# A change to a kernel

A Trainium2 kernel in raw Bass. Each change is traced through the code before it is run; then its result is given, and at the end why.

## The inputs

From the reference program:

~~~python
D_MODEL = 1024
BATCH = 1
SEQ = 256
DEPTH = 2
CHUNK = 64
Q_BLOCK = 128
MLA_HEADS = 8
MLA_Q_LORA = 384
MLA_KV_LORA = 256
MLA_NOPE_DIM = 64
MLA_ROPE_DIM = 32
MLA_V_DIM = 64
ROPE_THETA = 10000.0
SWA_Q_HEADS = 8
SWA_KV_HEADS = 2
SWA_HEAD_DIM = 64
SWA_WINDOW = 128
SWA_WINDOW_CHUNKS = SWA_WINDOW // CHUNK
DENSE_FF = 2816
N_EXPERTS = 8
TOP_K = 2
EXPERT_FF = 3584
N_DENSE = (DEPTH + 1) // 2
N_MOE = DEPTH // 2
N_BRANCHES = 2
RMS_EPS = 1e-6
NEG_INF = -1e30
IN_SIZES = (
    MLA_Q_LORA,
    MLA_KV_LORA,
    MLA_ROPE_DIM,
    SWA_Q_HEADS * SWA_HEAD_DIM,
    SWA_KV_HEADS * SWA_HEAD_DIM,
    SWA_KV_HEADS * SWA_HEAD_DIM,
    N_BRANCHES * D_MODEL,
)
IN_COLS = sum(IN_SIZES)
IN_OFFSETS = [int(v) for v in np.cumsum(IN_SIZES)[:-1]]
kernel_name = "hybrid_mla_swa_sink_moe_streaming"
_drawn_inputs = setup_inputs
def setup_inputs(seed: int = 0) -> dict:
    key = jax.random.key(seed)
    ks = jax.random.split(key, 32)
    f32 = jnp.float32
    def nrm(k, shape, fan_in):
        return jax.random.normal(k, shape, f32) * (fan_in ** -0.5)
    def gain(k, shape):
        return 1.0 + 0.1 * jax.random.normal(k, shape, f32)
    return {
        "x": jax.random.normal(ks[0], (BATCH, SEQ, D_MODEL), f32),
        "g_attn_norm": gain(ks[1], (DEPTH, D_MODEL)),
        "w_in": nrm(ks[2], (DEPTH, D_MODEL, IN_COLS), D_MODEL),
        "b_gate": 0.1 * jax.random.normal(ks[3], (DEPTH, N_BRANCHES * D_MODEL), f32),
        "g_q_norm": gain(ks[4], (DEPTH, MLA_Q_LORA)),
        "w_q_up": nrm(ks[5], (DEPTH, MLA_Q_LORA, MLA_HEADS * (MLA_NOPE_DIM + MLA_ROPE_DIM)), MLA_Q_LORA),
        "g_kv_norm": gain(ks[6], (DEPTH, MLA_KV_LORA)),
        "w_kv_up": nrm(ks[7], (DEPTH, MLA_KV_LORA, MLA_HEADS * (MLA_NOPE_DIM + MLA_V_DIM)), MLA_KV_LORA),
        "sinks": jax.random.normal(ks[8], (DEPTH, SWA_Q_HEADS), f32),
        "w_br_mla": nrm(ks[9], (DEPTH, MLA_HEADS * MLA_V_DIM, D_MODEL), MLA_HEADS * MLA_V_DIM),
        "w_br_swa": nrm(ks[10], (DEPTH, SWA_Q_HEADS * SWA_HEAD_DIM, D_MODEL), SWA_Q_HEADS * SWA_HEAD_DIM),
        "w_out": nrm(ks[11], (DEPTH, D_MODEL, D_MODEL), D_MODEL),
        "g_ffn_norm": gain(ks[12], (DEPTH, D_MODEL)),
        "dense_w_gate": nrm(ks[13], (N_DENSE, D_MODEL, DENSE_FF), D_MODEL),
        "dense_w_up": nrm(ks[14], (N_DENSE, D_MODEL, DENSE_FF), D_MODEL),
        "dense_w_down": nrm(ks[15], (N_DENSE, DENSE_FF, D_MODEL), DENSE_FF),
        "w_router": nrm(ks[16], (N_MOE, D_MODEL, N_EXPERTS), D_MODEL),
        "moe_w_gate": nrm(ks[17], (N_MOE, N_EXPERTS, D_MODEL, EXPERT_FF), D_MODEL),
        "moe_w_up": nrm(ks[18], (N_MOE, N_EXPERTS, D_MODEL, EXPERT_FF), D_MODEL),
        "moe_w_down": nrm(ks[19], (N_MOE, N_EXPERTS, EXPERT_FF, D_MODEL), EXPERT_FF),
        "g_final": gain(ks[20], (D_MODEL,)),
    }
def setup_inputs(seed=0):
    import zlib
    import numpy as np
    out = dict(_drawn_inputs(seed))
    spreads = {}
    factors = {'g_q_norm': 3.485, 'sinks': 2.873}
    for name, (base, spread) in spreads.items():
        noise = np.random.default_rng([zlib.crc32(name.encode()), seed]).standard_normal(out[name].shape)
        drawn = base * np.exp(spread * noise) if base else spread * noise
        out[name] = __import__('jax').numpy.asarray(drawn.astype(out[name].dtype))
    for name, factor in factors.items():
        out[name] = (out[name] * factor).astype(out[name].dtype)
    return out
~~~

## The kernel

This version passes the check below. Parts that the changes do not touch are left out, as marked.

~~~python
from contextlib import ExitStack
import concourse.bass as bass
from concourse import mybir
F32 = mybir.dt.float32
F32R = mybir.dt.float32r
I32 = mybir.dt.int32
ALU = mybir.AluOpType
ACT = mybir.ActivationFunctionType
AX = mybir.AxisListType.X
P = 128
D = 1024
SEQ = 256
NB = SEQ // P
KD = D // P
DEPTH = 2
# ... lines 16 to 24 left out
NE = 8
# ... lines 26 to 37 left out
UNIT = 2048
HALVED = 2
R = 6
S = 3
N = 512
# ... lines 43 to 47 left out
EU = 6 * EG
# ... lines 49 to 53 left out
K_IDENT = K_DIST + SEQ
# ... lines 55 to 58 left out
K_ALL = K_KEY + NE
SMALL = P // 2
QUARTER = P // 4
WIDE = 3 * QUARTER
SMALL_AT = (0, 2, 5, 7)
# ... lines 64 to 73 stand in the diff
for kind in range(2):
    for b in range(NB):
# ... lines 76 to 80 left out
LAST = [max(f for f, x in enumerate(FILLS) if x[:2] == (kind, b)) for kind in range(2) for b in range(NB)]
MLA_FILLS = sum(x[0] == 0 for x in FILLS)
EXPS = [sum(len(x[2]) for x in FILLS[:f + 1]) for f in range(NF)]
AUG = QK + NB
# ... lines 85 to 91 stand in the diff
        units.append((w[k0 * P:(k0 + kt) * P, c0:c0 + n].rearrange("(k p) n -> p k n", p=P), kt, n))
    for l in range(DEPTH):
# ... lines 94 to 130 left out
    UM = len(units)
    assert UM == at[1, "ffn"]
    with ExitStack() as ctx:
        used = [(nc.sbuf_base + 31) // 32 * 32]
        def place(name, shape, dt, offset=None):
            size = 4
            for s in shape[1:]:
                size *= s
            if offset is None:
                offset = used[0]
                used[0] += (size + 31) // 32 * 32
            assert offset + size <= nc.sbuf_usable_end, (name, offset + size)
            return nc.alloc_sbuf_tensor_at(name, shape, dt, offset=offset)
        def sem(name):
            return ctx.enter_context(nc.semaphore(name))
        o_raw = used[0]
        raw = place("raw", [P, R, UNIT], F32)
        o_w = used[0]
        parts = place("parts", [P, S, 2, UNIT], F32R)
        whi, wlo = parts[:, :, 0, :], parts[:, :, 1, :]
        xs = place("xs", [P, NB, D], F32)
# ... lines 152 to 181 left out
        cwT = place("cwT", [P, SEQ], F32, o_o + 7168)
        gout = place("gout", [P, NB, D], F32, o_xn)
        gfin = place("gfin", [P, D], F32, o_g + 8192)
        xT = place("xT", [P, KD + KD * SEQ], F32, o_g)
# ... lines 186 to 192 stand in the diff
        av_again = place("av_again", [P, 2, N], F32, o_qT + 4096)
        pairs = [place(f"pair{i}", [P, 2, UNIT], F32, o) for i, o in enumerate(
            [o_raw + 8 * UNIT * i for i in range(R // 2)] + [o_o + 8192, o_qT, o_h, o_g] + [o_w + 8 * UNIT * i for i in range(S)])]
        o_bg = used[0]
        bg = place("bg", [P, 2, N], F32)
        oe = place("oe", [P, D], F32, o_bg)
        o_sx = used[0]
# ... lines 200 to 222 left out
        rank = place("rank", [P, NB, NE], F32, o_sx + 1088)
# ... lines 224 to 226 left out
        psum8 = place("psum8", [P, NB], F32, o_sx + 1312)
        comb = place("comb", [P, NB, NE], F32, o_sx + 1344)
        pos = place("pos", [P, NB, NE], F32, o_sx + 1408)
        most = place("most", [P, 1], F32, o_sx + 1472)
# ... lines 231 to 249 stand in the diff
        past = place("past", [P, NB, AGAIN, NE], F32, o_sx + 3744)
        comb_again = place("comb_again", [P, NB, AGAIN, NE], F32, o_sx + 3872)
        pick = place("pick", [P, NB, P], F32)
        cw = place("cw", [P, NB, P], F32)
        A = [ctx.enter_context(nc.psum_tensor(f"A{i}", [P, N], F32)) for i in range(4)]
        T = [ctx.enter_context(nc.psum_tensor(f"T{i}", [P, N], F32)) for i in range(2)]
        DN = [ctx.enter_context(nc.psum_tensor(f"DN{i}", [P, N], F32)) for i in range(2)]
        TB = T + DN
        ident = cst[:, K_IDENT:K_IDENT + P]
        before = cst[:, K_BEFORE:K_BEFORE + P]
        LOW, QK_PAIR, H_PAIR, G_PAIR, W_PAIR = (R // 2 + i for i in range(5))
        raw_landed = [sem(f"raw_landed{i}") for i in range(R)]
        pair_landed = raw_landed[::2] + [sem(f"pair_landed{i}") for i in range(LOW, len(pairs))]
        EARLY_PAIRS = [LOW, QK_PAIR, H_PAIR] + list(range(W_PAIR, W_PAIR + S))
        hi_done = sem("hi_done")
        lo_done = sem("lo_done")
        unit_used = sem("unit_used")
        const_landed = pair_landed[LOW]
        gain_landed = sem("gain_landed")
        last_landed = sem("last_landed")
        LAST_UNIT = UM + NE * EU - 1
        x_landed = sem("x_landed")
        turned_landed = pair_landed[W_PAIR:W_PAIR + 3]
        first_landed = pair_landed[QK_PAIR:QK_PAIR + HALVED]
        first_hi, first_lo = sem("first_hi"), sem("first_lo")
        sink_landed = sem("sink_landed")
        rows_landed = sem("rows_landed")
        router_landed = sem("router_landed")
        gfin_landed = sem("gfin_landed")
        bg_landed = [sem(f"bg_landed{i}") for i in range(2)]
        out_landed = sem("out_landed")
        ones_set = sem("ones_set")
        act_own = sem("act_own")
        dve_own = sem("dve_own")
        def layered(name):
            return [sem(f"{name}{l}") for l in range(DEPTH)]
        norm_root, norm_inv = sem("norm_root"), sem("norm_inv")
        NORM_AT = {0: 1, 2: 2, 1: 3, 3: 4, 4: 6}
        rows_ready = sem("rows_ready")
        norm_T, norm_hi, norm_lo = sem("norm_T"), sem("norm_hi"), sem("norm_lo")
# ... lines 290 to 306 left out
        x_added = layered("x_added")
        silu_done, ff_ready = layered("silu_done"), layered("ff_ready")
        ff_T, ff_hi, ff_lo = layered("ff_T"), layered("ff_hi"), layered("ff_lo")
        down_done = sem("down_done")
        wr_gained, half_out = sem("wr_gained"), sem("half_out")
        turned_out = sem("turned_out")
        logits_done = sem("logits_done")
        mask_ready, counted = sem("mask_ready"), sem("counted")
        lmax_ready, lexp_done = sem("lmax_ready"), sem("lexp_done")
        routed, selected, comb_ready = sem("routed"), sem("selected"), sem("comb_ready")
        picked, gathered = sem("picked"), sem("gathered")
# ... lines 318 to 335 stand in the diff
        LAST_ROUND = len(FIRST_PAIRS)
        PAIRS = NE * EU // 2
# ... lines 338 to 343 left out
        def place_loads():
            order = list(FIRST_PAIRS)
            held = {}
# ... lines 347 to 354 stand in the diff
                placed[g] = (pair, held.get(pair), loads[pair])
                held[pair] = g
            return placed, loads, held[G_PAIR]
        PLACED, LOADS, LAST_IN_G = place_loads()
# ... lines 359 to 386 left out
        def split_hi(act, u, e=None):
            n = UNIT if u >= UM else units[u][1] * units[u][2]
            act.wait_ge(landed_at(u), raw_there(u, e))
            if u >= S:
                act.wait_ge(unit_used, u - S + 1 + times(e, EU))
            nc.scalar.activation(split_slot(u)[0][:, :n], raw_of(u)[:, :n], ACT.Copy).then_inc(hi_done, 1)
# ... lines 393 to 422 left out
        def qk_target(i):
            if i < 4:
# ... lines 425 to 430 stand in the diff
        QB = T + A[:2] + T + DN
        QT_ORDER = [0, 1, 4, 5, 2, 3, 6, 7]
        OUT = [DN, A[2:]]
        COUNTS = [A[2]] + DN
        def is_small(e):
            return e in SMALL_AT
        def slots_of(e):
            return SMALL if is_small(e) else WIDE
# ... lines 439 to 454 left out
        def _(sp):
# ... lines 456 to 461 left out
            def load(u, src, kt, n, e=None):
                if u >= UM:
                    sp.wait_ge(lo_done, u - R + 1 - NE * EU + times(e, EU))
# ... lines 465 to 468 left out
            def load_pair(g, src):
                pair, held, _ = PLACED[g]
                if held is not None:
                    sp.wait_ge(unit_used, used_by(held))
                elif pair < LOW:
                    sp.wait_ge(lo_done, last_in(pair) + 1)
# ... lines 475 to 483 left out
                else:
                    sp.wait_ge(unit_used, max(u for u in range(UM) if u % S == pair - W_PAIR) + 1)
                if g < PAIRS - 1:
                    sp.dma_start(pairs[pair][:].rearrange("p w n -> p (w n)"), src).then_inc(pair_landed[pair], 16)
# ... lines 488 to 563 left out
        def _(act):
            own = [0]
            def done(ins):
                own[0] += 1
                ins.then_inc(act_own, 1)
                return own[0]
# ... lines 570 to 802 left out
            def small_sums(e, j, u):
                act.wait_ge(unit_used, u + (2 if e < NE - 1 else 3))
                nc.scalar.activation(halves[:SMALL, 0, :], A[j % 2][SMALL:, :], ACT.Copy).then_inc(small_out, 1)
                act.wait_ge(folded, EG * e + j + 1)
                nc.scalar.activation(one_sg[:SMALL], one_sg[:SMALL], ACT.Silu).then_inc(silu_done[1], 1)
# ... lines 808 to 810 left out
                nc.scalar.activation(halves[:SMALL, 1, :], A[2 + j % 2][SMALL:, :], ACT.Copy).then_inc(small_out, 1)
            def wide_sums(e, j, u):
                gate, up = A[j % 2], A[2 + j % 2]
                act.wait_ge(unit_used, u + 3)
                nc.scalar.activation(pT[QUARTER:2 * QUARTER, 0, :], gate[3 * QUARTER:, :], ACT.Copy).then_inc(wide_out, 1)
# ... lines 816 to 818 left out
                nc.scalar.activation(pT[2 * QUARTER:WIDE, 1, :], up[:QUARTER, :], ACT.Copy).then_inc(wide_out, 1)
                act.wait_ge(folded, EG * e + j + 1)
                nc.scalar.activation(one_sg[:WIDE], one_sg[:WIDE], ACT.Silu).then_inc(silu_done[1], 1)
                nc.scalar.activation(pT[:QUARTER, 1, :], up[3 * QUARTER:, :], ACT.Copy).then_inc(wide_out, 1)
                nc.scalar.activation(pT[QUARTER:2 * QUARTER, 1, :], up[QUARTER:2 * QUARTER, :], ACT.Copy
                                     ).then_inc(wide_out, 1)
            def expert(e):
# ... lines 826 to 836 stand in the diff
                        nc.scalar.activation(aTf[:, (j - 1) % 2, :, :w], narrow(turned_bank(j), w), ACT.Copy
                                             ).then_inc(ff_hi[1], 1)
                    if j < EG and is_small(e):
# ... lines 840 to 852 stand in the diff
                    nc.scalar.activation(oe[:, 0:N], DN[0][:], ACT.Copy).then_inc(oe_act, 1)
                    return
                act.wait_ge(unit_used, UM + (e + 1) * EU)
                if is_small(e):
                    if e:
                        act.wait_ge(oe_dve, e)
                    nc.scalar.activation(halves[:SMALL, 0, :], DN[0][SMALL:, :], ACT.Copy).then_inc(small_out, 1)
                    nc.scalar.activation(halves[:SMALL, 1, :], DN[1][SMALL:, :], ACT.Copy).then_inc(oe_act, 1)
                else:
# ... lines 862 to 864 left out
                    nc.scalar.activation(pT[2 * QUARTER:WIDE, 1, :], DN[1][:QUARTER, :], ACT.Copy).then_inc(wide_out, 1)
                    nc.scalar.activation(oe[:QUARTER, N:], DN[1][3 * QUARTER:, :], ACT.Copy).then_inc(wide_out, 1)
                    nc.scalar.activation(oe[QUARTER:2 * QUARTER, N:], DN[1][QUARTER:2 * QUARTER, :], ACT.Copy
                                         ).then_inc(oe_act, 1)
            def expert_again(base, n, e):
                ahead = Lead(act, split_hi, base, base + EU, e)
                ahead.next += S
                for j in range(EG + 1):
                    u = base + group_at(j)
                    ahead.to(u + (5 if j < EG else 2))
                    if j:
                        act.wait_ge(ff_T[1], EG * n + j + e * EG)
                        nc.scalar.activation(aTh[:, (j - 1) % 2], turned_bank(j)[:].rearrange("p (k t) -> p k t", k=4),
                                             ACT.Copy).then_inc(ff_hi[1], 1)
                    if j == EG:
                        ahead.to(u + 3)
                    if j < EG:
                        act.wait_ge(unit_used, u + 2 + e * EU)
                        if j >= 2:
# ... lines 884 to 890 stand in the diff
                nc.scalar.activation(oe[:, 0:N], DN[0][:], ACT.Copy).then_inc(oe_act, 1)
            def last_root(again):
# ... lines 893 to 916 left out
            act.wait_ge(routed, 1)
# ... lines 918 to 922 left out
            with act.Else():
                act.wait_ge(unit_used, UM + NE * EU)
                act.wait_ge(x_added[1], X_AGAIN)
# ... lines 926 to 930 left out
                act.wait_ge(x_added[1], X_AGAIN + 4 * AGAIN * NE)
# ... lines 932 to 934 left out
        def _(dve):
            own = [0]
            def done(ins):
                own[0] += 1
                ins.then_inc(dve_own, 1)
                return own[0]
            def settle():
                dve.wait_ge(dve_own, own[0])
# ... lines 943 to 968 left out
            for l in range(DEPTH):
# ... lines 970 to 1166 left out
                if l == 0:
# ... lines 1168 to 1170 left out
                    for j in range(DG + 1):
# ... lines 1172 to 1194 left out
                        for g in {0: [], DG - 1: [], DG: [DG - 1, DG]}.get(j, [j]):
                            if g == DG:
                                lead.to(at[1, "in"] + 1)
                            for i, (b, h, bank) in enumerate(down_order(g)):
                                if i == 3:
                                    dve.wait_ge(unit_used, u0 + down_at(g - 1, DG) + (2 if g < DG else m // SEQ))
# ... lines 1201 to 1203 left out
                                dve.wait_ge(x_added[0], 4 * g)
                                nc.vector.tensor_tensor(c, bank[:], c, ALU.add).then_inc(x_added[0], 1)
                    dve.wait_ge(x_added[0], X_DENSE)
# ... lines 1207 to 1210 left out
            def rank_block(b):
# ... lines 1212 to 1225 left out
                nc.vector.tensor_scalar(mask[:, b], rank[:, b], 2.0, None, ALU.is_lt).then_inc(mask_ready, 1)
            def first_pick(b):
# ... lines 1228 to 1231 left out
                nc.vector.tensor_scalar(pick[:, b], cst[:, K_IOTA + 1:K_IOTA + 1 + P], pos[:, b, 0:1], None,
                                        ALU.is_equal).then_inc(picked, 1)
# ... lines 1234 to 1249 left out
            nc.vector.sem_inc(lmax_ready, 1)
            done(nc.vector.tensor_tensor(outdone[:], key[:].unsqueeze(1).broadcast_to([P, NE, NE]),
                                         key[:].unsqueeze(2).broadcast_to([P, NE, NE]), ALU.is_gt))
            settle()
# ... lines 1254 to 1273 stand in the diff
            settle()
            done(nc.vector.tensor_scalar(flag[:], most[:], 0.5, None, ALU.is_gt))
            settle()
            nc.vector.sem_inc(routed, 1)
            settle()
            nc.vector.tensor_copy(expert_at[:], order[:]).then_inc(routed, 1)
            def combine():
# ... lines 1281 to 1287 left out
                nc.vector.tensor_tensor(comb[:], pe8[:], psum8[:].unsqueeze(2).broadcast_to([P, NB, NE]), ALU.mult
                                        ).then_inc(comb_ready, 1)
            def pick_next(e):
# ... lines 1291 to 1293 left out
                done(nc.vector.tensor_tensor(turn_pos[:], pos[:], is_next[:].unsqueeze(1).broadcast_to([P, NB, NE]),
                                             ALU.mult))
                settle()
# ... lines 1297 to 1305 stand in the diff
                dve.wait_ge(selected, chosen_before + 1)
                for b in range(NB):
                    nc.vector.tensor_scalar(pick[:, b], cst[:, K_IOTA:K_IOTA + P],
                                            posc[:, b:b + 1], None, ALU.is_equal).then_inc(picked, 1)
# ... lines 1310 to 1319 left out
            def weigh_last():
# ... lines 1321 to 1324 left out
                nc.vector.tensor_reduce(posc[:], last_pos[:], AX, ALU.add).then_inc(selected, 1)
                nc.vector.tensor_reduce(combc[:], last_comb[:], AX, ALU.add).then_inc(selected, 1)
                dve.wait_ge(selected, 2)
                slots = cst[:, K_IOTA:K_IOTA + SMALL].unsqueeze(1).broadcast_to([P, 2, SMALL])
                for b in range(NB):
# ... lines 1330 to 1341 stand in the diff
                    k = 4 * i + kk
                    c = G_LAYER + G_FFN + k
# ... lines 1344 to 1346 left out
            def add_spread(b, banks, full, value, added):
                for h in range(2):
                    dve.wait_ge(full, value + h)
                    c = xs[:, b, h * N:(h + 1) * N]
                    nc.vector.tensor_tensor(c, banks[h][:], c, ALU.add).then_inc(added, 1)
# ... lines 1352 to 1363 left out
            def wide_gated(e, j):
# ... lines 1365 to 1367 left out
                nc.vector.tensor_tensor(one_sg[:WIDE], gate[:WIDE, :], pT[:WIDE, 0, :], ALU.add).then_inc(folded, 1)
# ... lines 1369 to 1375 left out
                nc.vector.tensor_tensor(one_av[:WIDE], pT[:WIDE, 1, :], one_sg[:WIDE], ALU.mult
                                        ).then_inc(ff_ready[1], 1)
            def expert(e):
# ... lines 1379 to 1397 stand in the diff
                elif is_small(e):
                    dve.wait_ge(small_out, copies(e, EG))
                    done(nc.vector.tensor_tensor(oe[:SMALL, :N], DN[0][:SMALL, :], halves[:SMALL, 0, :], ALU.add))
                    dve.wait_ge(oe_act, e + 1)
                    nc.vector.tensor_tensor(oe[:SMALL, N:], DN[1][:SMALL, :], halves[:SMALL, 1, :], ALU.add
                                            ).then_inc(oe_dve, 1)
                    dve.wait_ge(oe_dve, e + 1)
                    done(nc.vector.memset(pT[:QUARTER, 0, :], 0.0))
                    settle()
                else:
# ... lines 1408 to 1411 left out
                    nc.vector.tensor_tensor(oe[third, N:], DN[1][third, :], pT[third, 1, :], ALU.add).then_inc(oe_dve, 1)
            def expert_again(base, n, e):
                ahead = Lead(dve, split_lo, base, base + EU, e)
                ahead.next += S
                for j in range(EG + 1):
# ... lines 1417 to 1424 left out
                    if j < EG:
                        ahead.to(u + (7 if j < EG - 1 else 6))
                        dve.wait_ge(unit_used, u + 4 + e * EU)
# ... lines 1428 to 1431 left out
                dve.wait_ge(unit_used, base + EU + e * EU)
                nc.vector.tensor_copy(oe[:, N:], DN[1][:]).then_inc(oe_dve, 1)
# ... lines 1434 to 1436 left out
            def last_adds():
                dve.wait_ge(x_added[1], X_AGAIN)
# ... lines 1439 to 1441 left out
            def add_last(b, h):
# ... lines 1443 to 1447 left out
                else:
                    nc.vector.tensor_tensor(c, A[0][:], c, ALU.add).then_inc(last_added, 1)
# ... lines 1450 to 1485 left out
        def _(pe):
# ... lines 1487 to 1529 left out
            for l in range(DEPTH):
# ... lines 1531 to 1657 left out
                def values(f):
# ... lines 1659 to 1797 left out
            pe.wait_ge(x_added[1], 2)
# ... lines 1799 to 1801 left out
            pe.wait_ge(x_added[1], 3)
# ... lines 1803 to 1807 left out
            pe.wait_ge(x_added[1], 4)
# ... lines 1809 to 1828 left out
            def gather_next(i, e):
                w = slots_of(e)
                pe.wait_ge(picked, NB * (e + 1))
                for kk in range(4):
                    k = 4 * i + kk
                    for b in range(NB):
                        last = nc.tensor.matmul(T[0][:, kk * P:kk * P + w], xn[:, b, k * P:(k + 1) * P], pick[:, b, :w],
                                                start=b == 0, stop=b == NB - 1)
                last.then_inc(gathered, 1)
            def spread(b, banks, full):
# ... lines 1839 to 1844 stand in the diff
            def small_products(e, u, h, bank, border):
                w = there(e, u)
# ... lines 1847 to 1862 left out
            def hold_residual():
                pe.wait_ge(x_added[1], X_AGAIN)
# ... lines 1865 to 1867 left out
            def last_spread():
                for b in range(NB):
                    for h in range(2):
                        i = 2 * b + h
                        if i == 0:
                            pe.wait_ge(oe_act, NE)
                        if i == 1:
                            pe.wait_ge(oe_dve, NE)
# ... lines 1876 to 1925 left out
                        last = product(1, 2, 1, 2, True, True)
                last.then_inc(unit_used, 1)
# ... lines 1928 to 1935 stand in the diff
                    last = nc.tensor.transpose(turned_bank(j)[:, k * w:(k + 1) * w], one_av[:w, k * P:(k + 1) * P],
                                               ident[:w, :w])
                last.then_inc(ff_T[1], 1)
            def turn_weights(count):
                pe.wait_ge(weighed, NB * count)
                for b in range(NB):
                    last = nc.tensor.transpose(T[1][:, b * P:(b + 1) * P], cw[:, b], ident)
# ... lines 1943 to 1950 stand in the diff
                    if j == EG - 1 and i == (0 if is_small(e) else 1):
                        turn_gated(e, EG)
            def small_expert(e):
                for j in range(EG + 1):
                    u = UM + e * EU + group_at(j)
# ... lines 1956 to 1965 stand in the diff
                    if j < EG:
                        if j >= 2:
# ... lines 1968 to 1975 left out
            def last_expert(e):
                for j in range(EG + 1):
                    u = UM + e * EU + group_at(j)
                    if j < EG:
# ... lines 1980 to 1987 stand in the diff
                        turn_weights(1)
                    if j == EG - 1:
# ... lines 1990 to 1995 left out
            def wide_expert(e):
                for j in range(EG + 1):
                    u = UM + e * EU + group_at(j)
                    if j < EG:
                        if j >= 2:
                            pe.wait_ge(silu_done[1], EG * e + j - 1)
# ... lines 2002 to 2010 stand in the diff
                    if j < EG:
                        if j == 0:
# ... lines 2013 to 2019 left out
            def expert_again(base, n, e):
# ... lines 2021 to 2028 left out
                    last.then_inc(unit_used, 1)
                def turn_again(j):
# ... lines 2031 to 2037 stand in the diff
                        last = nc.tensor.transpose(turned_bank(j)[:, k * P:(k + 1) * P], av_again[:, q, k * P:(k + 1) * P],
                                                   ident)
# ... lines 2040 to 2082 left out
            with pe.If(more > 0):
                pe.wait_ge(last_added, 2 * NB)
                with pe.Fori(0, AGAIN * NE) as e:
                    head(NE, e)
                    expert_again(UM + NE * EU, NE, e)
                    pe.wait_ge(oe_act, NE + 1 + e)
                    pe.wait_ge(oe_dve, NE + 1 + e)
                    for b in range(NB):
                        spread(b, DN, oe_full)
                        pe.wait_ge(x_added[1], X_AGAIN + 2 * b + 2 + e * 4)
        @block.gpsimd
        def _(pool):
            pool.wait_ge(x_landed, 16)
            for src, dst in enumerate((qT, kT)):
                pool.dma_start(dst[QK:AUG], mask_rows[:, src:src + 1, :].broadcast_to([NB, HEADS, SEQ])
                               ).then_inc(rows_landed, 16)
# ... lines 2099 to 2140 stand in the diff
_INS = ["x", "w_in", "b_gate", "w_q_up", "w_kv_up", "sinks", "w_br_mla", "w_br_swa", "w_out", "dense_w_gate",
        "dense_w_up", "dense_w_down", "w_router", "moe_w_in", "moe_w_down", "g_final"]
# ... lines 2143 to 2182 left out
def kernel(**inputs):
# ... lines 2184 to 2187 left out
    arrays, args = {}, []
    laid = {"moe_w_in": pairs_of_columns(np.asarray(inputs["moe_w_gate"]), np.asarray(inputs["moe_w_up"])),
            "moe_w_down": pairs_of_rows(np.asarray(inputs["moe_w_down"]))}
    for name in _INS:
        a = laid[name] if name in laid else np.ascontiguousarray(np.asarray(inputs[name]))
        arrays[f"in_{name}"] = a
        args.append(nc.dram_tensor(f"in_{name}", a.shape, F32, kind="ExternalInput").ap())
    arrays["in_x_turned"] = turned_input(inputs["x"], inputs["g_attn_norm"])
    args.append(nc.dram_tensor("in_x_turned", (P, KD + KD * SEQ), F32, kind="ExternalInput").ap())
    arrays["in_gain_columns"] = columns_of_gains(*(inputs[f"g_{n}_norm"] for n in ("attn", "q", "kv", "ffn")))
    args.append(nc.dram_tensor("in_gain_columns", (P, DEPTH * G_LAYER), F32, kind="ExternalInput").ap())
    arrays["shape_constants"] = shape_constants()
    args.append(nc.dram_tensor("shape_constants", (P, K_ALL), F32, kind="ExternalInput").ap())
# ... lines 2201 to 2207 stand in the diff
~~~

## The check

Each version is built for the chip and then run in the instruction-level simulator with its race detector on. The run must end, and the outputs must be finite and agree with the reference within bounds. A version can fail by a data race, a semaphore race, a deadlock, NaN or inf, wrong values, a read of memory that it has not written, or a refusal by the build. The simulator fills memory that was never written with NaN and refuses most reads of bytes that still belong to an earlier tile.

## Change 1, to the kernel above

~~~diff
--- before.py
+++ after.py
@@ -64,10 +64,6 @@
 RANK_AT = (7, 0, 4, 1, 2, 5, 3, 6)
 LAST_RANK = RANK_AT[NE - 1]
 AGAIN = 2
-SHIFT = (NE - len(SMALL_AT)) * (WIDE - SMALL)
-ROWS = (NE - 1) * SMALL + SHIFT
-def first_row(rank):
-    return min(rank * WIDE, rank * SMALL + SHIFT, LAST_RANK * SMALL + SHIFT)
 G_LAYER = KD + KQ + KKV + KD
 G_ATTN, G_Q, G_KV, G_FFN = 0, KD, KD + KQ, KD + KQ + KKV
 FILLS = []
@@ -85,7 +81,7 @@
 QT_FILLS = 8
 def trunk(nc, x, w_in, b_gate, w_q_up, w_kv_up, sinks, w_br_mla, w_br_swa, w_out, dense_w_gate, dense_w_up,
           dense_w_down, w_router, moe_w_in, moe_w_down, g_final, x_turned, gain_columns, consts,
-          mask_rows, out, rows_out):
+          mask_rows, out):
     units = []
     at = {}
     def rows(w, k0, kt, c0, n):
@@ -186,7 +182,6 @@
         xf = place("xf", [P, 2, NB, 4, P], F32, o_o)
         o_qT = used[0]
         qT = place("qT", [P, HEADS, SEQ], F32)
-        back = [place(f"back{b}", [P, 2, D], F32, o) for b, o in enumerate((o_w, o_w + 4 * UNIT))]
         o_kT = used[0]
         kT = place("kT", [P, HEADS, SEQ], F32)
         sg_again = place("sg_again", [P, 2, N], F32, o_qT)
@@ -231,19 +226,16 @@
         flag = place("flag", [P, 1], I32, o_sx + 1504)
         posc = place("posc", [P, NB], F32, o_sx + 1536)
         combc = place("combc", [P, NB], F32, o_sx + 1568)
-        fit, row, turn_pos, row_out, kept, kept_comb, chosen, part = (
-            place(f"slot_{n}", [P, NB, NE], F32, o_sx + 2048 + 64 * i) for i, n in enumerate(
-                ("fit", "row", "turn_pos", "row_out", "kept", "kept_comb", "chosen", "part")))
-        row_sum = place("row_sum", [P, NB], F32, o_sx + 2560)
-        back_w = place("back_w", [P, 2, NB], F32, o_sx + 2592)
+        turn_pos = place("turn_pos", [P, NB, NE], F32, o_sx + 2176)
+        turn_comb = place("turn_comb", [P, NB, NE], F32, o_sx + 2240)
+        next_comb = place("next_comb", [P, 2, NB], F32, o_sx + 2592)
         next_pos = place("next_pos", [P, NB], F32, o_sx + 2624)
         is_next = place("is_next", [P, NE], F32, o_sx + 2688)
-        slot_out = place("slot_out", [P, 2, NB], I32, o_sx + 2656)
         outdone = place("outdone", [P, NE, NE], F32, o_sx + 2720)
         taken = place("taken", [P, NE, NE], F32, o_sx + 2976)
-        key, place_of, small, rank_row, room, is_last, not_last, excess, order, small_row = (
+        key, place_of, small, room, is_last, excess, order = (
             place(f"turn_{n}", [P, NE], F32, o_sx + 3232 + 32 * i) for i, n in enumerate(
-                ("key", "place", "small", "row", "room", "is_last", "not_last", "excess", "order", "small_row")))
+                ("key", "place", "small", "room", "is_last", "excess", "order")))
         expert_at = place("expert_at", [P, NE], I32, o_sx + 3584)
         last_pos = place("last_pos", [P, NB, NE], F32, o_sx + 3616)
         last_comb = place("last_comb", [P, NB, NE], F32, o_sx + 3680)
@@ -318,18 +310,18 @@
         he_hi, he_lo = sem("he_hi"), sem("he_lo")
         cw_T, cw_out = sem("cw_T"), sem("cw_out")
         weighed = sem("weighed")
-        rows_landed_out, weights_known, back_landed = sem("rows_out"), sem("weights_known"), sem("back_landed")
-        pool_own = sem("pool_own")
+        spread_full = sem("spread_full")
         small_out, wide_out, folded = sem("small_out"), sem("wide_out"), sem("folded")
         oe_full, oe_act, oe_dve = sem("oe_full"), sem("oe_act"), sem("oe_dve")
         last_full, last_added, last_squared = sem("last_full"), sem("last_added"), sem("last_squared")
         X_DENSE = 4 + 4 * DG
-        X_AGAIN = 4 + 2 * NB
+        X_AGAIN = 4 + 4 * (NE - 1)
+        def x_before(e):
+            return 4 + 4 * e
         def times(e, per):
             return 0 if e is None else e * per
         def in_main(u):
             return UM <= u < UM + NE * EU
-        BACK_PAIR = W_PAIR
         FREED_W = [W_PAIR + u % S for u in range(UM - S, UM)]
         LATE = 6
         FIRST_PAIRS = [1, 2, QK_PAIR, LOW, G_PAIR, FREED_W[0], 0] + FREED_W[1:] + [H_PAIR]
@@ -347,8 +339,7 @@
             loads = [sum(raw_slot(u) == s for u in range(UM)) for s in range(0, R, 2)] + [int(p in EARLY_PAIRS) for p in range(LOW, len(pairs))]
             placed = {}
             for g in range(PAIRS):
-                pair = next(i for i in order if (g < PAIRS - EU // 2 or i != BACK_PAIR)
-                            and (g < PAIRS - LAST_ROUND or i != G_PAIR))
+                pair = next(i for i in order if g < PAIRS - LAST_ROUND or i != G_PAIR)
                 order.remove(pair)
                 order.append(pair)
                 loads[pair] += 1
@@ -425,6 +416,8 @@
                 return qT[0:QK, 2 * i:2 * i + 2, :].rearrange("p h t -> p (h t)"), QK, N, MLA_SCALE
             return kT[0:QK, 2 * i - 8:2 * i - 6, :].rearrange("p h t -> p (h t)"), QK, N, 1.0
         HELD = {1: A[1], 2: A[3], 3: T[0]}
+        SPREAD = [DN[0], DN[1], A[1], A[3]]
+        SPREAD_ORDER = [2, 3, 0, 1]
         BR = [[A[:2], A[2:]], [DN, T]]
         MB = A[:2] + T
         KV = [A[:2], DN]
@@ -826,11 +819,6 @@
                 following = e < NE - 1
                 for j in range(EG + 1):
                     u = UM + e * EU + group_at(j)
-                    if e and j == 0:
-                        act.wait_ge(oe_act, e)
-                        act.wait_ge(oe_dve, e)
-                        r, w = first_row(RANK_AT[e - 1]), slots_of(e - 1)
-                        act.dma_start(rows_out[r:r + w, :], oe[:w, :]).then_inc(rows_landed_out, 16)
                     if j:
                         w = slots_of(e)
                         act.wait_ge(ff_T[1], EG * e + j)
@@ -840,13 +828,14 @@
                         small_sums(e, j, u)
                     elif j < EG:
                         wide_sums(e, j, u)
-                    if e == NE - 1 and j == 1:
-                        act.wait_ge(cw_T, 1)
-                        nc.scalar.activation(cwT[:], T[1][:, :SEQ], ACT.Copy).then_inc(cw_out, 1)
+                    if j == 1:
+                        act.wait_ge(cw_T, e + 1)
+                        w = slots_of(e) if following else P
+                        nc.scalar.activation(cwT[:w], T[1][:w, :SEQ], ACT.Copy).then_inc(cw_out, 1)
                     if following and j >= EG - 1:
                         tokens_in(j - EG + 1, e + 1, T[0])
                 if e:
-                    act.wait_ge(rows_landed_out, 16 * e)
+                    act.wait_ge(spread_full, 4 * e)
                 if e == NE - 1:
                     nc.scalar.activation(st[:, 14:15], eps[:], ACT.Sqrt)
                     act.wait_ge(half_out, 2)
@@ -884,7 +873,7 @@
                             act.wait_ge(ff_ready[1], EG * n + j - 1 + e * EG)
                         nc.scalar.activation(sg_again[:, j % 2, :], A[j % 2][:], ACT.Silu).then_inc(silu_done[1], 1)
                     if j == 1:
-                        act.wait_ge(cw_T, e + 2)
+                        act.wait_ge(cw_T, NE + 1 + e)
                         nc.scalar.activation(cwT[:], T[1][:, :SEQ], ACT.Copy).then_inc(cw_out, 1)
                 ahead.to(base + EU)
                 act.wait_ge(unit_used, base + EU + e * EU)
@@ -1254,20 +1243,14 @@
             done(nc.vector.tensor_reduce(place_of[:], outdone[:], AX, ALU.add))
             settle()
             done(nc.vector.tensor_scalar(small[:], place_of[:], NE - len(SMALL_AT) - 0.5, None, ALU.is_gt))
-            done(nc.vector.tensor_scalar(small_row[:], place_of[:], float(SMALL), float(SHIFT), ALU.mult, ALU.add))
             settle()
             done(nc.vector.tensor_tensor(taken[:], place_of[:].unsqueeze(1).broadcast_to([P, NE, NE]),
                                          ranks.unsqueeze(2).broadcast_to([P, NE, NE]), ALU.is_equal))
-            done(nc.vector.scalar_tensor_tensor(rank_row[:], place_of[:], float(WIDE), small_row[:], ALU.mult, ALU.min))
             done(nc.vector.tensor_scalar(is_last[:], place_of[:], float(LAST_RANK), None, ALU.is_equal))
-            done(nc.vector.tensor_scalar(not_last[:], place_of[:], float(LAST_RANK), None, ALU.not_equal))
             done(nc.vector.tensor_scalar(room[:], small[:], float(SMALL - WIDE), float(WIDE), ALU.mult, ALU.add))
             settle()
             done(nc.vector.tensor_tensor(taken[:], taken[:], ranks.unsqueeze(1).broadcast_to([P, NE, NE]), ALU.mult))
             done(nc.vector.tensor_tensor(excess[:], counts, room[:], ALU.subtract))
-            done(nc.vector.tensor_tensor(fit[:], pos[:], room[:].unsqueeze(1).broadcast_to([P, NB, NE]), ALU.is_lt))
-            done(nc.vector.scalar_tensor_tensor(row[:], rank_row[:].unsqueeze(1).broadcast_to([P, NB, NE]),
-                                               float(first_row(LAST_RANK)), pos[:], ALU.min, ALU.add))
             settle()
             done(nc.vector.tensor_reduce(most[:], excess[:], AX, ALU.max))
             done(nc.vector.tensor_reduce(order[:], taken[:], AX, ALU.add))
@@ -1297,9 +1280,18 @@
                 done(nc.vector.tensor_reduce(next_pos[:], turn_pos[:], AX, ALU.add))
                 settle()
                 dve.wait_ge(gathered, 2 * e)
+                dve.wait_ge(cw_T, e)
                 for b in range(NB):
                     nc.vector.tensor_scalar(pick[:, b, :w], cst[:, K_IOTA:K_IOTA + w], next_pos[:, b:b + 1], None,
                                             ALU.is_equal).then_inc(picked, 1)
+            def weight_next(e):
+                done(nc.vector.tensor_scalar(is_next[:], place_of[:], float(RANK_AT[e]), None, ALU.is_equal))
+                settle()
+                done(nc.vector.tensor_tensor(turn_comb[:], comb[:], is_next[:].unsqueeze(1).broadcast_to([P, NB, NE]),
+                                             ALU.mult))
+                settle()
+                done(nc.vector.tensor_reduce(next_comb[:, e % 2], turn_comb[:], AX, ALU.add))
+                settle()
             def choose(col, chosen_before):
                 nc.vector.tensor_copy(posc[:], past[:].rearrange("p b r e -> p b (r e)")[:, :, bass.ds(col, 1)].rearrange(
                     "p b a -> p (b a)")).then_inc(selected, 1)
@@ -1330,12 +1322,13 @@
                     nc.vector.tensor_scalar(cw[:, b].rearrange("p (r s) -> p r s", r=2), slots,
                                             posc[:, b:b + 1], combc[:, b:b + 1], ALU.is_equal, ALU.mult
                                             ).then_inc(weighed, 1)
-            def add_back(b, r):
-                dve.wait_ge(back_landed, 16 * 2 * NB)
-                dve.wait_ge(weights_known, 1)
-                dve.wait_ge(x_added[1], 4 + 2 * b + r)
-                nc.vector.scalar_tensor_tensor(xs[:, b, :], back[b][:, r, :], back_w[:, r, b:b + 1], xs[:, b, :],
-                                               ALU.mult, ALU.add).then_inc(x_added[1], 1)
+            def add_before(e):
+                for i in SPREAD_ORDER:
+                    b, h = i // 2, i % 2
+                    c = xs[:, b, h * N:(h + 1) * N]
+                    dve.wait_ge(spread_full, 4 * (e - 1) + SPREAD_ORDER.index(i) + 1)
+                    nc.vector.scalar_tensor_tensor(c, SPREAD[i][:], next_comb[:, (e - 1) % 2, b:b + 1], c,
+                                                   ALU.mult, ALU.add).then_inc(x_added[1], 1)
             def tokens_low(i, n, e, bank):
                 dve.wait_ge(he_hi, 8 * n + 4 * i + 4 + e * 8)
                 for kk in range(4):
@@ -1379,19 +1372,22 @@
                 for j in range(EG + 1):
                     if e == 0 and j == 0:
                         combine()
+                        dve.wait_ge(comb_ready, 1)
+                        weight_next(0)
+                    if e and j == 0:
+                        add_before(e)
                     if e == NE - 2 and j == EG - 2:
                         weigh_last()
                     if j < EG and is_small(e):
                         small_gated(e, j)
                     elif j < EG:
                         wide_gated(e, j)
-                    if e == NE - 1 and 4 <= j < 4 + NB:
-                        for r in range(2):
-                            add_back(j - 4, r)
                     if e < NE - 1 and j == 2:
                         pick_next(e + 1)
+                    if e < NE - 2 and j == 3:
+                        weight_next(e + 1)
                 if e:
-                    dve.wait_ge(rows_landed_out, 16 * e)
+                    dve.wait_ge(spread_full, 4 * e)
                 if e == NE - 1:
                     dve.wait_ge(unit_used, UM + NE * EU)
                     nc.vector.tensor_copy(oe[:, N:], DN[1][:]).then_inc(oe_dve, 1)
@@ -1839,6 +1835,20 @@
                 for h in range(2):
                     nc.tensor.matmul(banks[h][:], cwT[:, b * P:(b + 1) * P], oe[:, h * N:(h + 1) * N],
                                      start=True, stop=True).then_inc(full, 1)
+            def spread_before(e):
+                pe.wait_ge(cw_out, e)
+                pe.wait_ge(oe_act, e)
+                pe.wait_ge(oe_dve, e)
+                w = slots_of(e - 1)
+                for i in SPREAD_ORDER:
+                    b, h = i // 2, i % 2
+                    nc.tensor.matmul(SPREAD[i][:], cwT[:w, b * P:(b + 1) * P], oe[:w, h * N:(h + 1) * N],
+                                     start=True, stop=True).then_inc(spread_full, 1)
+            def turn_pick(e):
+                w = slots_of(e)
+                for b in range(NB):
+                    last = nc.tensor.transpose(T[1][:w, b * P:(b + 1) * P], pick[:, b, :w], ident)
+                last.then_inc(cw_T, 1)
             def there(e, u):
                 pe.wait_ge(landed_at(u), raw_there(u))
                 return raw_of(u)
@@ -1928,8 +1938,8 @@
             def turn_gated(e, j):
                 w = slots_of(e)
                 pe.wait_ge(ff_ready[1], EG * e + j)
-                if j == 2 and e == NE - 1:
-                    pe.wait_ge(cw_out, 1)
+                if j == 2:
+                    pe.wait_ge(cw_out, e + 1)
                 if j > 2:
                     pe.wait_ge(ff_hi[1], EG * e + j - (2 if j < EG else 1))
                 for k in range(4):
@@ -1943,8 +1953,7 @@
                 last.then_inc(cw_T, 1)
             def down(e, j):
                 if e and j == 1:
-                    pe.wait_ge(oe_act, e)
-                    pe.wait_ge(oe_dve, e)
+                    pe.wait_ge(x_added[1], x_before(e))
                 pe.wait_ge(ff_hi[1], EG * e + j)
                 for i in range(2):
                     (small_down if is_small(e) else wide_down)(e, UM + e * EU + down_at(j - 1, EG) + i, j, i, (j - 1) % 2)
@@ -1956,10 +1965,16 @@
                     if j < EG:
                         if j >= 2:
                             pe.wait_ge(silu_done[1], EG * e + j - 1)
+                        if e and j == 1:
+                            pe.wait_ge(x_added[1], x_before(e) - 2)
                         for h in range(2):
                             small_products(e, u + 2 * h, h, A[j % 2], j == 0)
+                    if e and j == 0:
+                        spread_before(e)
                     if 0 < j < EG:
                         turn_gated(e, j)
+                    if j == 1:
+                        turn_pick(e)
                     if j == EG:
                         pe.wait_ge(he_hi, 8 * (e + 1) + 4)
                         gather_next(1, e + 1)
@@ -1980,8 +1995,12 @@
                         if j >= 2:
                             pe.wait_ge(silu_done[1], EG * e + j - 1)
                             pe.wait_ge(ff_ready[1], EG * e + j - 1)
+                        if j == 1:
+                            pe.wait_ge(x_added[1], x_before(e) - 2)
                         small_products(e, u, 0, A[j % 2], j == 0)
                         small_products(e, u + 1, 0, A[2 + j % 2], False)
+                    if j == 0:
+                        spread_before(e)
                     if 0 < j < EG:
                         turn_gated(e, j)
                     if j == 1:
@@ -2002,9 +2021,15 @@
                             pe.wait_ge(ff_ready[1], EG * e + j - 1)
                         if j == 0:
                             pe.wait_ge(he_hi, 8 * e + 4)
+                        if j == 1:
+                            pe.wait_ge(x_added[1], x_before(e) - 2)
                         wide_pair(e, u, 0, A[j % 2], A[2 + j % 2])
+                    if j == 0:
+                        spread_before(e)
                     if 0 < j < EG:
                         turn_gated(e, j)
+                    if j == 1:
+                        turn_pick(e)
                     if j == EG:
                         pe.wait_ge(he_hi, 8 * (e + 1) + 4)
                         gather_next(1, e + 1)
@@ -2031,7 +2056,7 @@
                     q = (j - 1) % 2
                     pe.wait_ge(ff_ready[1], EG * n + j + e * EG)
                     if j == 2:
-                        pe.wait_ge(cw_out, e + 2)
+                        pe.wait_ge(cw_out, NE + 1 + e)
                     if j > 2:
                         pe.wait_ge(ff_lo[1], j - (2 if j < EG else 1) + e * EG)
                     for k in range(4):
@@ -2099,42 +2124,7 @@
             pool.dma_start(sk[:], sinks.rearrange("(a l) h -> a l h", a=1).broadcast_to([P, DEPTH, HEADS])
                            ).then_inc(sink_landed, 16)
             pool.dma_start(wr[:], w_router[0].rearrange("(k p) e -> p k e", p=P)).then_inc(router_landed, 16)
-            own = [0]
-            def done(ins):
-                own[0] += 1
-                ins.then_inc(pool_own, 1)
-            def settle():
-                pool.wait_ge(pool_own, own[0])
-            def of_turn(r, values, out):
-                done(pool.tensor_scalar(chosen[:], rank[:], float(r), None, ALU.is_equal))
-                settle()
-                done(pool.tensor_tensor(part[:], chosen[:], values[:], ALU.mult))
-                settle()
-                for w in (4, 2):
-                    done(pool.tensor_tensor(part[:, :, :w], part[:, :, :w], part[:, :, w:2 * w], ALU.add))
-                    settle()
-                done(pool.tensor_tensor(out, part[:, :, 0], part[:, :, 1], ALU.add))
-                settle()
-            pool.wait_ge(routed, 1)
-            done(pool.tensor_tensor(kept[:], fit[:], not_last[:].unsqueeze(1).broadcast_to([P, NB, NE]), ALU.mult))
-            settle()
-            done(pool.tensor_tensor(row_out[:], row[:], kept[:], ALU.mult))
-            pool.wait_ge(comb_ready, 1)
-            done(pool.tensor_tensor(kept_comb[:], comb[:], kept[:], ALU.mult))
-            settle()
-            for r in range(2):
-                of_turn(r, row_out, row_sum[:])
-                done(pool.tensor_copy(slot_out[:, r, :], row_sum[:]))
-                of_turn(r, kept_comb, back_w[:, r, :])
-            pool.sem_inc(weights_known, 1)
             pool.wait_ge(gathered, 2 * NE)
-            pool.wait_ge(rows_landed_out, 16 * (NE - 1))
-            pool.wait_ge(unit_used, UM + (NE - 1) * EU)
-            for b in range(NB):
-                for r in range(2):
-                    pool.indirect_dma_start(back[b][:, r, :], None, rows_out,
-                                            bass.IndirectOffsetOnAxis(ap=slot_out[:, r, b:b + 1], axis=0)
-                                            ).then_inc(back_landed, 16)
             pool.wait_ge(unit_used, used_by(LAST_IN_G))
             pool.dma_start(gfin[:], g_final.rearrange("(a d) -> a d", a=1).broadcast_to([P, D])
                            ).then_inc(gfin_landed, 16)
@@ -2201,7 +2191,6 @@
     arrays["shape_mask_rows"] = shape_mask_rows()
     args.append(nc.dram_tensor("shape_mask_rows", (NB, 2, SEQ), F32, kind="ExternalInput").ap())
     args.append(nc.dram_tensor("out", (1, SEQ, D), F32, kind="ExternalOutput").ap())
-    args.append(nc.dram_tensor("outputs_by_slot", (ROWS, D), F32).ap())
     trunk(nc, *args)
     r = run_bass_kernel_spmd(nc, [arrays], core_ids=[0])
     return r.results[0]["out"]
~~~

### Trace

1. The diff, in order.
- `SHIFT`, `ROWS`, `first_row`, and `rows_out` go; the DRAM argument goes from the signature and from `kernel`.
- `back` tiles go (in `o_w`).
- Small tiles: `turn_comb` +2240, `next_comb` +2592, `turn_pos` +2176; seven `turn_*` tiles from +3232 instead of ten.
- Semaphores: `rows_out`, `weights_known`, `back_landed`, `pool_own` go; `spread_full` comes. `X_AGAIN` becomes 4+4*7=32; `x_before(e)`=4+4e.
- `BACK_PAIR` goes from `place_loads`.
- `SPREAD` = DN0, DN1, A1, A3, in order 2, 3, 0, 1.
- ACT: the DMA of `oe` goes; `cwT` is copied in every expert; waits on `spread_full`.
- DVE: row arithmetic goes; `weight_next`, `add_before` come; `pick_next` waits on `cw_T`.
- PE: `spread_before`, `turn_pick`, and waits on `x_added[1]` and `cw_out`.
- Pool: the row arithmetic and the indirect DMAs go.

2. Small tiles. `turn_pos` is NB*NE*4 = 64 bytes, 2176..2240; `turn_comb` 2240..2304; `next_comb` 16 bytes at 2592; `next_pos` 2624; `is_next` 2688..2720, exactly up to `outdone`. Seven tiles of 32 bytes end at 3456, below `expert_at` at 3584. There is no overlap among the printed tiles. The names tuple and its list both have seven entries in one order.

3. Arithmetic. `pick[:, b, s]` is 1 where a token has position s. The transpose of `[128, w]` against `ident` gives `[w, 128]`, which is `T[1][:w, b*P:(b+1)*P]`. `cwT[:w, ...]` as the stationary operand and `oe[:w, ...]` as the moving one give 128 tokens by 512, one bank. Each is then scaled by `next_comb[:, (e-1)%2, b:b+1]`, that expert's weight, and added to `xs`. Tokens beyond the room match no column and so add zero; the again path takes them, as before. The last expert keeps `cw`, which already holds the weights, so `weight_next(7)` is not needed.

4. Which weights are live? `weight_next(0)` runs at e=0, j=0 after `comb_ready`; `weight_next(e+1)` at j=3 for e=0..5, so experts 0..6 are covered. `add_before(e)` for e=1..7 reads expert e-1: 0..6. At e=1, j=0 slot 0 is read; at e=1, j=3 slot (2)%2=0 is overwritten, later on the same engine and behind the `settle()` waits of `weight_next`. `settle()` after the reduce covers the read as a scalar, which the Trainium skill's Vector engine page says needs a wait. `is_next` is shared with `pick_next` at j=2, whose multiply is settled before `weight_next` writes it.

5. `x_added[1]`: 4 before the experts. `add_before(1)` brings it to 8 = `x_before(1)`; `add_before(4)` to 20; `add_before(7)` to 32 = `X_AGAIN`. `x_before(e) - 2` is reached after A1 and A3, the first two in `SPREAD_ORDER`. `spread_full` reaches 4(e-1)+1..4e in PE order, and the DVE waits match index by index.

6. `cw_T`: `turn_pick(0)` gives 1, `turn_pick(6)` gives 7, `turn_weights(1)` gives 8, the again trips 9+e. ACT waits e+1, and then NE+1+e = 9+e. `cw_out` follows, and PE waits e+1 and NE+1+e. `turn_weights` still waits `NB * count` on `weighed`, which the added transposes do not change. The counts agree.

7. Can `pick` be overwritten under `turn_pick(e)`? `pick_next(e+1)` waits `cw_T` >= e+1 and `gathered` >= 2(e+1). It closes. `pick` for e was ready because `gather_next(i, e)` waits `picked` >= NB*(e+1); the first gather's lines are left out.

8. `cwT` write after read: ACT copies it in e, j=1 after `cw_T` >= e+1. PE issues `turn_pick(e)` after `spread_before(e)`, and the matmuls complete in program order by the Trainium skill's TensorE page, so the read of the previous `cwT` is over. Reading: `spread_before(e)` waits `cw_out` >= e.

9. `oe`: `spread_before(e)` waits `oe_act` and `oe_dve` >= e. Before writing it again, ACT and DVE in expert e wait `spread_full` >= 4e. All rows 0..w-1 are written: 64 for a small expert; for a wide one the printed ends cover three quarters. The removed DMA read the same `oe[:w]`.

10. PSUM A1 and A3 at j=0 of e. The previous odd group is j=5 (EG = 3584/512 = 7). `turn_gated(e-1, 6)` waits `ff_ready` >= 7(e-1)+6, which follows the gating of j=5, so both banks have been read. The first products into them in e, at j=1, wait `x_before(e) - 2`. Products of j=0 go into A0 and A2. In `small_expert` the second products are left out, but they follow that wait on the same queue.

11. DN: ACT's last copy increments `oe_act` and DVE's last add `oe_dve`, so both banks are read before the spread. `down(e, 1)` waits for `x_before(e)` before PE overwrites them.

12. T1 at j=1. The definition of `turned_bank` is left out. The wait `j - (2 if j < EG else 1)` fits T1 for the even j and for j=7. Is T1 still being read when `turn_pick(e)` writes it? `down(e-1, 7)` waits `ff_hi` >= 7(e-1)+7 before the next expert, so ACT has copied it. The next use, j=2, waits `cw_out` >= e+1. It closes.

13. Is there a cycle? PE in e, j=0 waits for the end of ACT and DVE in e-1, which wait on `unit_used` UM+e*EU, all issued, and on `spread_full` 4(e-1), issued an expert earlier. DVE's adds in e, j=0 wait for the spread only. PE at j=1 waits for those adds. ACT at j=1 copies `aTf` first, then takes its sums, then waits `cw_T`; PE's `turn_pick` needs only `ff_ready` 7e+1 from DVE's j=0. DVE at j=2 waits `cw_T` already given. No cycle appears.

14. Repeated adds to one `xs` address: the adds of one expert hit four disjoint pieces. The next expert's are ordered through `x_before(e)` on PE and then `spread_full`. The add has one PSUM input, one SBUF tensor and a pointer scalar, all from partition 0; one PSUM tensor is the limit.

15. Loads and Pool: without `BACK_PAIR` the W pair is reused in the last expert, each time after `used_by(held)`. `G_PAIR` remains excluded at the end, and `LAST_IN_G` is derived from the same table. ACT's again branch waits `unit_used` UM+NE*EU. Pool's `gfin` load retains its waits.

16. `cwT` is at `o_o + 7168`, 1024 bytes, ending where the LOW pair starts at `o_o + 8192`. It is now live from expert 0. `xf` at `o_o` spans 8192 bytes and covers it; its uses are left out, its shape suggesting the router input, finished before the experts. Whether `pT` of the wide experts lies there cannot be settled, since its placement is left out.

17. Weighing: no failing step was found. The riskiest access is the copy into `cwT` in every expert, ordered against readers by `act.wait_ge(cw_T, e + 1)`; its address sharing is the remaining doubt. The banks close on `x_before`. The forecast is a pass.

Verdict before the run: it passes the check (chance of passing: 85 in 100).

### Result

The version failed with a data race.

~~~text
RaceCondition: Single-core race (core 0)
WRITE(halves_101) without proper synchronization with prior op READ(pT_100) which is DVE instruction #585, but this WRITE is only synchronized with DVE instructions through #584.
Prior Instruction I-5056 : DVE TensorTensor wait:S[wide_out]>=29 out=[dt.float32@oe_97_set:[[1024, 96], [1, 512]]] in=[dt.float32@DN0_set:[[512, 96], [1, 512]], dt.float32@pT_100_set:[[1024, 96], [1, 512]]] op=AluOpType.add  update:S[dve_own]++1
Current Instruction I-2968 : ACT Activation wait:S[unit_used]>=171 out=[dt.float32@halves_101_set:[[1024, 64], [1, 512]]] in=[dt.float32@A0_set+32768:[[512, 64], [1, 512]], 0, 1, 0] func=ActivationFunctionType.Copy  update:S[small_out]++1
~~~

## Trying a fix

The message sets a DVE add, which reads 96 partitions of `pT` with DN0 into `oe` at a wide expert's end, against the ACT copy of `A0` into `halves` in the next small expert's `small_sums`, likely at j=0 of expert 2. The two tiles share bytes. The copy waits only `unit_used` >= 171, so it is ordered with DVE through #584 and not with #585. PE's issued units say nothing of that add. The deleted block `if e and j == 0:` served the row DMA, but its `act.wait_ge(oe_dve, e)` also held back this copy. A repair must order ACT's first scratch write in every expert after DVE's preceding `oe_dve` increment. At the top of ACT's `expert` one wait covers `halves` and the same hazard for the `pT` writes in `wide_sums`.

~~~diff
--- before.py
+++ after.py
@@ -818,4 +818,6 @@
             def expert(e):
                 following = e < NE - 1
+                if e:
+                    act.wait_ge(oe_dve, e)
                 for j in range(EG + 1):
                     u = UM + e * EU + group_at(j)
~~~

The `oe_dve` increment sits on DVE's last output add, behind the add that reads `pT`, so ACT's next copies follow both. DVE reaches that increment on ACT's work of the previous expert and on `spread_full` 4(e-1), which PE has issued by then; no cycle or changed count arises. The remaining risk is a fault in a later expert or in the final branch, hidden until now; a pass is the likelier outcome. Chance of passing: 85 in 100.

The patched version passed the check.

The pass confirms that ordering ACT after `oe_dve` in the preceding expert cures the race; the patched version was not run on a chip. It gives up only the overlap of ACT's first copies with DVE's closing adds. For wide experts the cause rests on left-out lines: the `u + 3` wait in `wide_sums` may already lie past `spread_before`, so there the new wait may be surplus, and no run tested it alone. The repair's "must" for every expert was therefore too strong: what is needed is that each write of the shared bytes comes after the adds that read them, and `oe_dve` is one count that gives it.

## Why change 1 failed

The Trainium skill's architecture page says that engines run in parallel and that unsynchronised access to one memory is a real hazard. Before the change, ACT's wait ahead of the row DMA kept the scratch buffer safe. In `small_expert` the first products come before `spread_before(e)`, where PE itself waits on `oe_dve`, so their count cannot replace it. On a chip the add could take the next expert's sums; not run.

The trace in hindsight. Step 9 followed the removed block only as far as `oe`: "The removed DMA read the same `oe[:w]`." It did not list what else `act.wait_ge(oe_dve, e)` ordered.

The sharing shows in the printed code: after the small expert's final adds DVE runs `memset(pT[:QUARTER, 0, :], 0.0)`, restoring a quarter that the printed lines of small experts otherwise name only through `halves`. Even without that hint, wide expert 4 after wide expert 3 rewrites `pT` by name, which calls for the same check.

Step 13 said PE in e, j=0 waits for the end of ACT and DVE in e-1. That holds only at `spread_before`, which in `small_expert` comes after the j=0 products that release ACT. The `unit_used` count there orders ACT after PE, not ACT after DVE's closing adds. Step 16 looked at `pT` only for overlap with `cwT`, and step 17 then took `cwT` for the riskiest access, which was the wrong buffer.

To carry over. When a removed transfer takes its waits with it, list every later access that those waits also ordered, reads and writes, on that engine and on engines that wait for it, scratch buffers and their aliases included. For each one that conflicts with an earlier access, find the order that now covers it.
